# A change to a kernel

A Trainium2 kernel in raw Bass. Each change is traced through the code before it is run; then its result is given, and at the end why.

## The inputs

From the reference program:

~~~python
D_MODEL = 2048
BATCH = 1
SEQ = 256
DEPTH = 1
DEC_BATCH = 8
DEC_SEQ = 1
PAST_LEN = 2048
PAGE_SIZE = 128
A_GROUPS = 8
A_GROUP_DIM = D_MODEL // 16
A_WIDTH = A_GROUPS * A_GROUP_DIM
CHUNK = 128
B_HEADS = 8
B_HEAD_K = 128
B_HEAD_V = D_MODEL // 16
B_KW = B_HEADS * B_HEAD_K
B_VW = B_HEADS * B_HEAD_V
HGRN_CHUNK = 64
N_EXPERTS = 16
N_EXPERT_GROUPS = 4
EXPERTS_PER_GROUP = N_EXPERTS // N_EXPERT_GROUPS
TOP_K = 2
D_FF = D_MODEL // 2
ALPHA = (2.0 * DEPTH) ** 0.25
BETA = (8.0 * DEPTH) ** -0.25
LN_EPS = 1e-5
IN_COLS = 2 * A_WIDTH + 2 * B_KW + 2 * B_VW + 2 * D_MODEL
kernel_name = "hybrid_sgu_hgrn2_grouped_moe_deepnorm_step"
_drawn_inputs = setup_inputs
def setup_inputs(seed: int = 0) -> dict:
    key = jax.random.key(seed)
    ks = jax.random.split(key, 24)
    f32 = jnp.float32
    def nrm(k, shape, scale):
        return scale * jax.random.normal(k, shape, f32)
    return {
        "x_prompt": nrm(ks[0], (BATCH, SEQ, D_MODEL), 1.0),
        "x_sample": nrm(ks[1], (DEC_BATCH, DEC_SEQ, D_MODEL), 1.0),
        "state_hgrn": nrm(ks[2], (DEPTH, DEC_BATCH, B_HEADS, B_HEAD_K, B_HEAD_V), 0.5),
        "w_in": nrm(ks[3], (DEPTH, D_MODEL, IN_COLS), D_MODEL ** -0.5),
        "sgu_ln_g": 1.0 + nrm(ks[4], (DEPTH, A_WIDTH), 0.02),
        "sgu_ln_b": nrm(ks[5], (DEPTH, A_WIDTH), 0.02),
        "w_s": nrm(ks[6], (DEPTH, A_GROUPS, CHUNK, CHUNK), CHUNK ** -0.5),
        "b_s": 1.0 + nrm(ks[7], (DEPTH, A_GROUPS, CHUNK), 0.1),
        "lb_logits": nrm(ks[8], (DEPTH, B_KW), 0.5),
        "hgrn_norm_g": 1.0 + nrm(ks[9], (DEPTH, B_VW), 0.02),
        "w_out_a": nrm(ks[10], (DEPTH, A_WIDTH, D_MODEL), BETA * A_WIDTH ** -0.5),
        "w_out_b": nrm(ks[11], (DEPTH, B_VW, D_MODEL), BETA * B_VW ** -0.5),
        "w_o": nrm(ks[12], (DEPTH, D_MODEL, D_MODEL), BETA * D_MODEL ** -0.5),
        "ln1_g": 1.0 + nrm(ks[13], (DEPTH, D_MODEL), 0.02),
        "ln1_b": nrm(ks[14], (DEPTH, D_MODEL), 0.02),
        "router_w": nrm(ks[15], (D_MODEL, N_EXPERTS), D_MODEL ** -0.5),
        "router_b": nrm(ks[16], (N_EXPERTS,), 0.01),
        "w_gate": nrm(ks[17], (DEPTH, N_EXPERTS, D_MODEL, D_FF), D_MODEL ** -0.5),
        "w_up": nrm(ks[18], (DEPTH, N_EXPERTS, D_MODEL, D_FF), D_MODEL ** -0.5),
        "w_down": nrm(ks[19], (DEPTH, N_EXPERTS, D_FF, D_MODEL), BETA * D_FF ** -0.5),
        "ln2_g": 1.0 + nrm(ks[20], (DEPTH, D_MODEL), 0.02),
        "ln2_b": nrm(ks[21], (DEPTH, D_MODEL), 0.02),
    }
def setup_inputs(seed=0):
    import zlib
    import numpy as np
    out = dict(_drawn_inputs(seed))
    spreads = {}
    factors = {'sgu_ln_g': 22.142,
     'sgu_ln_b': 21.312,
     'hgrn_norm_g': 23.339,
     'ln2_g': 23.55,
     'ln2_b': 22.71,
     'router_b': 2.805,
     'b_s': 4.107}
    for name, (base, spread) in spreads.items():
        noise = np.random.default_rng([zlib.crc32(name.encode()), seed]).standard_normal(out[name].shape)
        drawn = base * np.exp(spread * noise) if base else spread * noise
        out[name] = __import__('jax').numpy.asarray(drawn.astype(out[name].dtype))
    for name, factor in factors.items():
        out[name] = (out[name] * factor).astype(out[name].dtype)
    return out
~~~

## The kernel

This version passes the check below. Parts that the changes do not touch are left out, as marked.

~~~python
from contextlib import ExitStack
import numpy as np
import concourse.bass as bass
from concourse import mybir
F32 = mybir.dt.float32
F32R = mybir.dt.float32r
I32 = mybir.dt.int32
ALU = mybir.AluOpType
ACT = mybir.ActivationFunctionType
AX = mybir.AxisListType
P = 128
D = 2048
NP_ = 256
NS = 8
T = NP_ + NS
KD = D // P
H = 8
W = H * P
FF = D // 2
E = 16
EG = 4
G4 = E // EG
CAP = 64
NOV = (2 * T) // CAP
NOVP = NOV // 2
NPAIR = E // 2
# ... lines 27 to 29 left out
SLOT = 4096
# ... lines 31 to 33 left out
N_IN = 80
# ... lines 35 to 40 left out
ONCE = 10
# ... lines 42 to 48 stand in the diff
def start_of(name):
    n = 0
    for g, _, k in GROUPS:
# ... lines 52 to 58 left out
def build(nc, x_t, w_in, ws_t, w00, b_s, lng, lnb, lbl, normg, state, woa, wob, wo, ln1g, ln1b, rw, rb,
          wg, wu, wd, ln2g, ln2b, y, st_p, st_s, v_s):
    with ExitStack() as ctx:
        def sem(name):
            return ctx.enter_context(nc.semaphore(name))
        HT = H * T
# ... lines 65 to 73 left out
        low, low_b = place("ring_low", [P, 4, SLOT])
        low_end, _ = place("low_end", [P, 2 * HT - SLOT])
        high, high_b = place("ring_high", [P, 4, SLOT])
        xt, xt_b = place("xt", [P, KD, T])
        reg_uv, uv_b = place("reg_uv", [P, 3 * HT])
        reg_pk, pk_b = place("reg_pk", [P, 2 * HT])
# ... lines 80 to 119 left out
        vi = fm(reg_uv, 0, H)
# ... lines 121 to 123 left out
        pcum = fm(reg_pk, 0, H)
        kf = fm(reg_pk, HT, H)
        ga = fm(reg_pk, 0, 2 * H)
        qf = fm(reg_qg, 0, H)
# ... lines 128 to 130 left out
        scum = up[:, 0:2048].rearrange("p (k t) -> p k t", t=NP_)
        sc = up[:, 2048:4096].rearrange("p (h a t) -> p h a t", a=2, t=P)
# ... lines 133 to 144 left out
        x1 = reg_uv[:, 3 * HT - 3 * D:3 * HT].rearrange("p (a c) -> p a c", c=D)
# ... lines 146 to 149 left out
        def by_four(bank):
            return bank.rearrange("t (p w) -> t w p", w=4)
# ... lines 152 to 158 stand in the diff
        hid = xtf[:, 0:512]
        hid_out = hid.rearrange("s (b w f) -> s b w f", b=2, w=2)
        def by_two(bank):
            return bank.rearrange("s (b f w) -> s b w f", b=2, w=2)
# ... lines 163 to 168 stand in the diff
        ones, _ = place("ones", [P, P])
        before = reg_qg[:, 2 * D:2 * D + P]
        quarter = before
        small, _ = place("small", [P, 648])
# ... lines 173 to 182 left out
        stat = take(90).rearrange("p (a n s) -> p a n s", a=3, s=6)
        mv = take(3 * 4).rearrange("p (a s) -> p a s", s=4)
# ... lines 185 to 196 left out
        own = take(2 * NS).rearrange("p (c b) -> p c b", b=NS)
        group_sum = take(E)
        assert at[0] <= 648, at
        pick, _ = place("pick", [P, 3, 2, CAP])
# ... lines 201 to 222 left out
        more, number, which, wtmp = (rtake(4 * E).rearrange("p (e b) -> p e b", b=4) for _ in range(4))
# ... lines 224 to 228 left out
        part1 = reg_pk[:, KD * P:KD * P + 3 * 512].rearrange("p (a c) -> p a c", c=512)
        osq = up[:, 2048:2048 + HT].rearrange("p (k t) -> p k t", t=T)
# ... lines 231 to 243 stand in the diff
        consts = sem("consts"); warm = sem("warm"); pool_chain = sem("pool_chain")
        gemm = sem("gemm"); act_evac = sem("act_evac"); dve_evac = sem("dve_evac")
        lb_exp = sem("lb_exp"); lb_sub = sem("lb_sub")
        f_ready = sem("f_ready"); logf = sem("logf"); k_ready = sem("k_ready")
        i_tr = sem("i_tr"); i_ev = sem("i_ev"); v_tr = sem("v_tr"); v_ev = sem("v_ev")
        lvl_exp = sem("lvl_exp"); lvl_z = sem("lvl_z"); lvl_mm = sem("lvl_mm"); lvl_cp = sem("lvl_cp"); lvl_up = sem("lvl_up")
# ... lines 250 to 256 left out
        h_tr = sem("h_tr"); h_ev = sem("h_ev"); l_var = sem("l_var"); l_std = sem("l_std"); l_inv = sem("l_inv"); l_shift = sem("l_shift"); x1_ready = sem("x1_ready"); res_mm = sem("res_mm"); res_ev = sem("res_ev")
        rw_ready = sem("rw_ready"); sums_mm = sem("sums_mm"); sums_ready = sem("sums_ready"); raw_mm = sem("raw_mm"); raw_ev = sem("raw_ev"); lg_mm = sem("lg_mm"); r_max = sem("r_max"); r_exp = sem("r_exp")
        sel_ready = sem("sel_ready"); rank_mm = sem("rank_mm"); count_mm = sem("count_mm"); plan_ready = sem("plan_ready")
        picked = sem("picked"); g_mm = sem("g_mm"); g_ev = sem("g_ev")
# ... lines 261 to 267 stand in the diff
        LEVEL_AT = [I0 + 4, V0 + 1, V0 + 5, V0 + 10, V0 + 15, V0 + 18, V0 + 21, V0 + 24]
# ... lines 269 to 279 left out
        def _(sp):
# ... lines 281 to 317 left out
            def expert_pair(i, experts, first=False, last=False):
                for m in range(ONCE if first else 0, UNITS):
# ... lines 320 to 324 left out
                    if last and m >= UNITS - 4:
                        q = m % 4
                        src = wd[experts[1], :, 512 * q:512 * q + 512].rearrange("(k p) n -> p k n", p=P)
# ... lines 328 to 333 left out
            expert_pair(NPAIR - 1, (E - 2, E - 1), last=True)
# ... lines 335 to 358 stand in the diff
            n = [0]
            def link(ins):
                n[0] += 1
                ins.then_inc(pool_chain, 1)
                pool.wait_ge(pool_chain, n[0])
# ... lines 364 to 366 left out
            pool.memset(eps, EPS)
# ... lines 368 to 374 stand in the diff
            link(pool.memset(valid, 1.0))
            link(pool.affine_select(out=valid[:, 2:3], in_=valid[:, 2:3], compare_op=ALU.is_ge, fill=0.0, base=NS - 1,
# ... lines 377 to 448 left out
            link(pool.memset(quarter, 0.0))
            for off in range(-3, 4):
# ... lines 451 to 456 stand in the diff
                pool.wait_ge(s_out[a], 16 * 2)
        @block.tensor
        def _(pe):
# ... lines 460 to 474 left out
                mm.then_inc(gemm, 1)
# ... lines 476 to 486 stand in the diff
                    pe.wait_ge(consts, 1)
                    pe.wait_ge(k_ready, 1)
# ... lines 489 to 501 stand in the diff
                        pe.wait_ge(i_ev, 6)
                    if lv == 2 and r < 3:
# ... lines 504 to 511 left out
                    mm.then_inc(lvl_mm, 1)
# ... lines 513 to 523 stand in the diff
                    pe.wait_ge(act_evac, I0 + 4)
                    transposes(i_tr, vi, 0, i_ev)
# ... lines 526 to 651 left out
            def to_tm(batch, js=range(4), done=True):
                for tt in range(3):
                    m = P if tt < 2 else NS
# ... lines 655 to 661 stand in the diff
                n = N_IN + N_OUT + j
# ... lines 663 to 672 left out
            to_tm(3, range(2, 3), done=False)
# ... lines 674 to 686 stand in the diff
            for s in range(2):
                mm = pe.matmul(psum[2][:, E * (s + 1):3 * E].rearrange("p (a e) -> p a e", e=E), ones[:, :],
                               sel[:, s:s + 1, :].broadcast_to([P, 2 - s, E]), start=False, stop=(s == 1))
            mm.then_inc(rank_mm, 1)
# ... lines 691 to 696 stand in the diff
# ... lines 697 to 702 left out
            def gather(p, parts):
                pe.wait_ge(picked, p + 1)
                pe.wait_ge(pick_ev, p)
                for r in parts:
# ... lines 707 to 713 stand in the diff
# ... lines 714 to 770 left out
            def down(i, a, gathered_next=True, first=False):
# ... lines 772 to 776 left out
                for q in range(4):
                    wt = unit(i, 12 * a + 8 + q, first).rearrange("p (k n) -> p k n", k=2)
                    for kk in range(2):
                        k = 2 * q + kk
                        for nn in range(4):
# ... lines 782 to 793 stand in the diff
                        pe.wait_ge(lob_dve, c - 1)
                    wt = by_block(unit(i, 20 + c))
                    for k in range(8):
# ... lines 797 to 805 stand in the diff
                mm.then_inc(sc_mm, 1)
            def scatter_last(i, c):
                if c < 3:
                    pe.wait_ge(lob_act, c + 1)
                    pe.wait_ge(lob_dve, c + 1)
# ... lines 811 to 816 stand in the diff
                    pe.matmul(psum[6 + tt][:, :], pick_t[:, P * tt:P * tt + P], ob[:, 512 * c:512 * c + 512], start=True, stop=True).then_inc(sc_mm, 1)
# ... lines 818 to 830 left out
            def pair(i, first=False, last=False, own=False):
                expert(i, 0, not first, last, first)
                if not first and not own:
                    scatter(i - 1)
                hid_transposed(i, 0)
                pick_transposed(i, first)
                down(i, 0, not last, first)
                expert(i, 1)
                if last:
                    down_last(i)
                else:
                    gather(i + 1, range(3))
                    hid_transposed(i, 1)
                    gather(i + 1, range(3, 4))
                    down(i, 1)
                    if own:
                        scatter(i)
            pe.wait_ge(picked, 1)
# ... lines 849 to 865 stand in the diff
            n = 0
            for name, _, tiles in GROUPS:
# ... lines 868 to 889 left out
            def exps(lv):
                if lv:
                    act.wait_ge(lvl_mm, 4 * (lv + 1))
                    act.wait_ge(lvl_up, lv)
                else:
# ... lines 895 to 902 stand in the diff
            for n in range(N_IN):
                name, j = evac_of[n]
                act.wait_ge(gemm, n + 1)
                src = psum[n % 4][:, 0:T]
# ... lines 907 to 988 left out
            def pair(i, last=False):
                for a in range(2):
                    act.wait_ge(w_used, i * UNITS + (W_FREE + 12 * a + 8))
                    if last and a:
                        act.activation(hid, psum[2][:, :], ACT.Silu).then_inc(silu, 1)
                    else:
                        act.activation(hid_out, by_two(psum[2 * a][:, :]), ACT.Silu).then_inc(silu, 1)
                    act.wait_ge(hid_tr, i * 2 + (a + 1))
                    act.copy(hidt.rearrange("p j f s -> p (j f s)"), psum[2 * a][:, :]).then_inc(hid_ev, 1)
                    if a == 0:
# ... lines 999 to 1004 stand in the diff
                            act.copy(ob[64:128, 512 * c:512 * c + 256], psum[4 + c % 2][0:64, 0:256]).then_inc(lob_act if c < 3 else ob_act, 1)
                    else:
                        act.wait_ge(w_used, i * UNITS + (W_FREE + 12 * a + 12))
                        act.copy(ob[64 * a:64 * a + 64, 0:512], psum[4][0:64, :])
                        act.copy(ob[64 * a:64 * a + 64, 512:1024], psum[4][64:128, :]).then_inc(ob_act, 1)
# ... lines 1010 to 1013 left out
            pairs = act.value_load(plan[0:1, 0:1], min_val=0, max_val=NOVP)
# ... lines 1015 to 1024 stand in the diff
            def link(ins):
                chain[0] += 1
                ins.then_inc(dve_chain, 1)
                dve.wait_ge(dve_chain, chain[0])
# ... lines 1029 to 1057 left out
            for h in range(H):
# ... lines 1059 to 1061 left out
                ins = dve.tensor_scalar(kf[:, h, :], kf[:, h, :], omlb[:, h:h + 1], None, ALU.mult)
            link(ins)
            link(dve.tensor_copy(fqk[:, 0, :, :], pcum[:, :, NP_:T]))
            dve.tensor_copy(fqk[:, 2, :, :], kf[:, :, NP_:T]).then_inc(f_ready, 1)
            lo_to(17)
# ... lines 1067 to 1081 stand in the diff
                    dve.copy_predicated(sc[:, 2 * r:2 * r + 2, :, :].rearrange("p h a t -> p (h a) t"),
                                        mask[:, lv + 1:lv + 2, :].bitcast(I32).broadcast_to([P, 4, P]),
                                        psum[4 + r][:, :].rearrange("p (h t) -> p h t", t=P)).then_inc(lvl_cp, 1)
                dve.wait_ge(lvl_cp, 4 * (lv + 2))
# ... lines 1086 to 1093 stand in the diff
                dve.wait_ge(lvl_up, lv + 1)
# ... lines 1095 to 1205 left out
            for r in range(Q_OUT):
# ... lines 1207 to 1218 left out
                for f in range(2):
# ... lines 1220 to 1222 left out
                    if r % 2 == 0:
                        ins = dve.tensor_tensor(ga[:, j, :], ga[:, j, :], psum[n % 4][:, 0:T], ALU.mult)
# ... lines 1225 to 1231 left out
                if r % 2 == 0 and r:
# ... lines 1233 to 1243 stand in the diff
                    dve.wait_ge(h_tr, 9 + 3 * half + tt + 1)
                    ins = dve.bn_stats(stat[0:m, tt, 3 + half, :], psum[4 + tt][0:m, 256 * half:256 * half + 256])
# ... lines 1246 to 1354 left out
            def out_part(i, c):
                dve.wait_ge(w_used, i * UNITS + (W_FREE + 20 + c + 1))
                dve.tensor_copy(ob[64:128, 512 * c + 256:512 * c + 512], psum[4 + c % 2][64:128, 0:256]).then_inc(lob_dve if c < 3 else ob_dve, 1)
            def add_part(i, c):
                for tt in range(2):
# ... lines 1360 to 1369 stand in the diff
                    dve.tensor_tensor(hid, hid, psum[3][:, :], ALU.mult).then_inc(hid_ready, 1)
# ... lines 1371 to 1403 left out
            def pair(i, last=False, own=False):
                weigh(i)
                if last:
                    for c in range(4):
                        residual(c)
                hidden(i, 0)
                if not own:
                    add_scattered(i - 1)
                if not last:
                    choose_next(i)
# ... lines 1414 to 1426 stand in the diff
                    if own:
                        add_scattered(i)
# ... lines 1429 to 1443 left out
            with dve.Fori(1, NPAIR - 1) as i:
                pair(i)
# ... lines 1446 to 1452 stand in the diff
                    pair(j + NPAIR, own=True)
                for tt in range(2):
                    for c in range(4):
                        dve.wait_ge(sc_ev, pairs * N_SC + NPAIR * N_SC)
# ... lines 1457 to 1508 stand in the diff
    from concourse.bass_utils import run_bass_kernel_spmd as run
# ... lines 1510 to 1528 left out
    for name, v in f32.items():
        arrays[name] = np.ascontiguousarray(v)
        args.append(nc.dram_tensor(name, arrays[name].shape, F32, kind="ExternalInput").ap())
    for name, shape in (("y", (T, D)), ("st_p", (H, P, P)), ("st_s", (NS, H, P, P)), ("v_rows", (NS, W))):
        args.append(nc.dram_tensor(name, shape, F32, kind="ExternalOutput").ap())
# ... lines 1534 to 1537 left out
~~~

## The check

Each version is built for the chip and then run in the instruction-level simulator with its race detector on. The run must end, and the outputs must be finite and agree with the reference within bounds. A version can fail by a data race, a semaphore race, a deadlock, NaN or inf, wrong values, a read of memory that it has not written, or a refusal by the build. The simulator fills memory that was never written with NaN and refuses most reads of bytes that still belong to an earlier tile.

## Change 1, to the kernel above

~~~diff
--- before.py
+++ after.py
@@ -42,7 +42,7 @@
 LEVELS = 8
 N_SC = 9
 WARM_UP = 15
-CUTS = (0, 2, 4, 6, 8, 12, 16)
+CUTS = (0, 2, 4, 6, 8, 10, 13, 16)
 CHUNKS = len(CUTS) - 1
 KEEP_WARM = 20
 FIRST = 3
@@ -152,7 +152,9 @@
         def in_four(out):
             return out.rearrange("t (w p) -> t w p", w=4)
         xg = reg_pk[:, 0:KD * P].rearrange("p (k s) -> p k s", s=P)
-        ln2p = low[:, 2, :].rearrange("p (a c) -> p a c", c=D)
+        ln2_gain = low[:, 1, 0:D]
+        scaled_acc = low[:, 2, :].rearrange("p (a c) -> p a c", c=D)
+        ln2_rows = reg_pk[:, KD * P:KD * P + 512]
         ln2q = low[:, 3, 0:1024].rearrange("p (a c) -> p a c", c=512)
         acc = reg_qg[:, 0:2 * D].rearrange("p (a c) -> p a c", c=D)
         xtf = xt[:, :, :].rearrange("p k t -> p (k t)")
@@ -163,6 +165,7 @@
         hidt = xtf[:, 512:1024].rearrange("p (j f s) -> p j f s", j=4, f=2)
         ob = xtf[:, 1024:1024 + D]
         once = {7: xtf[:, 0:SLOT], 9: reg_qg[:, 0:SLOT]}
+        shift_rows = xtf[:, 0:2 * P]
         acc_s = xtf[:, 1024 + D:1536 + D]
         pick_t = xtf[:, 1536 + D:1536 + D + 2 * P + 32]
         ident, _ = place("ident", [P, P])
@@ -231,13 +234,18 @@
         ostd = up[:, 5120:5120 + HT].rearrange("p (k t) -> p k t", t=T)
         def halves(buf, h, side):
             return buf[:, :, 0:NP_].rearrange("p k (b w x) -> p k b w x", w=2, x=h)[:, :, :, side, :]
+        def packed(h, side):
+            if h < 32:
+                return halves(z, h, side)
+            return z[:, :, P * side:P * side + P].rearrange("p k (b x) -> p k b x", x=h)
         def total(buf, h, side):
             return halves(buf, h, side)[:, :, :, h - 1:h].broadcast_to([P, H, NP_ // (2 * h), h])
         psum = [ctx.enter_context(nc.psum_tensor(f"bank{b}", [P, 512], F32)) for b in range(8)]
-        x_in = [sem(f"x_in{q}") for q in range(CHUNKS)]; side_in = sem("side_in"); par_in = sem("par_in"); ws_ready = sem("ws_ready"); ln1_in = sem("ln1_in"); router_in = sem("router_in")
+        x_in = [sem(f"x_in{q}") for q in range(CHUNKS - 1)]; side_in = sem("side_in"); par_in = sem("par_in"); ws_ready = sem("ws_ready"); ln1_in = sem("ln1_in"); router_in = sem("router_in")
         landed = [sem(f"landed{s}") for s in range(8)]
         w_used = sem("w_used"); once_in = {7: sem("once_in7"), 9: sem("once_in9")}
-        first_in = [sem(f"first_in{c}") for c in range(CHUNKS)]; first_hi = sem("first_hi"); first_lo = sem("first_lo")
+        x_in.append(once_in[7])
+        first_in = [sem(f"first_in{c}") for c in range(CHUNKS - 1)] + [once_in[9]]; first_hi = sem("first_hi"); first_lo = sem("first_lo")
         raw_in = [sem(f"raw_in{s}") for s in range(4)]; hi_ready = sem("hi_ready"); lo_ready = sem("lo_ready")
         xh_ready = sem("xh_ready"); xl_ready = sem("xl_ready"); yh_ready = sem("yh_ready"); yl_ready = sem("yl_ready")
         m_sum = sem("m_sum"); mh_ready = sem("mh_ready"); ml_ready = sem("ml_ready"); x_again_in = sem("x_again_in")
@@ -261,7 +269,7 @@
         silu = sem("silu"); hid_ready = sem("hid_ready"); hid_tr = sem("hid_tr"); hid_ev = sem("hid_ev")
         ob_act = sem("ob_act"); ob_dve = sem("ob_dve"); weighted = sem("weighted"); pick_tr = sem("pick_tr"); pick_ev = sem("pick_ev")
         sc_mm = sem("sc_mm"); sc_ev = sem("sc_ev")
-        ln2_in = sem("ln2_in"); ln2q_in = sem("ln2q_in"); quarter_ready = sem("quarter_ready"); s_part = sem("s_part"); s_avg = sem("s_avg"); y_shift = sem("y_shift"); lob_act = sem("lob_act"); lob_dve = sem("lob_dve"); acc_new = sem("acc_new"); y_mul = sem("y_mul"); again = sem("again"); y_ready = sem("y_ready"); ys_ready = sem("ys_ready"); y_out = sem("y_out")
+        rows_in = sem("rows_in"); gain_mm = sem("gain_mm"); gain_ev = sem("gain_ev"); xg_ready = sem("xg_ready"); shift_ready = sem("shift_ready"); shift_mm = sem("shift_mm"); shift_ev = sem("shift_ev"); rank_two = sem("rank_two"); ya_ready = sem("ya_ready"); ln2q_in = sem("ln2q_in"); quarter_ready = sem("quarter_ready"); s_part = sem("s_part"); s_avg = sem("s_avg"); lob_act = sem("lob_act"); lob_dve = sem("lob_dve"); again = sem("again"); y_ready = sem("y_ready"); ys_ready = sem("ys_ready"); y_out = sem("y_out")
         zeroed = sem("zeroed"); dve_chain = sem("dve_chain")
         I0, V0, U0, GA0, GB0 = (start_of(s) for s in ("i", "v", "u", "ga", "gb"))
         DIAG_AT, I_TR_AT, V_TR_AT = I0 + 1, (I0 + 5, V0), (V0 + 4, V0 + 8)
@@ -335,24 +343,30 @@
             sp.wait_ge(plan_ready, 1)
             pairs = sp.value_load(plan[0:1, 0:1], min_val=0, max_val=NOVP)
             with sp.If(pairs > 0):
+                sp.wait_ge(gain_ev, 4)
+                sp.wait_ge(xg_ready, 7)
                 with sp.Fori(0, pairs) as j:
                     e0 = sp.value_load(plan[0:1, bass.ds(j * 2 + 1, 1)], min_val=0, max_val=E - 1)
                     e1 = sp.value_load(plan[0:1, bass.ds(j * 2 + 2, 1)], min_val=0, max_val=E - 1)
                     expert_pair(j + NPAIR, (e0, e1))
             sp.wait_ge(w_used, pairs * UNITS + ((NPAIR - 1) * UNITS + W_FREE + 19))
             for a, par in enumerate((ln2g, ln2b)):
-                sp.dma_start(ln2p[:, a, :], par.partition_broadcast(P)).then_inc(ln2_in, 16)
-            for a, par in enumerate((ln2g, ln2b)):
                 for nn in range(4):
                     sp.dma_start(ln2q[32 * nn:32 * nn + 32, a, :], par[512 * nn:512 * nn + 512].partition_broadcast(32)).then_inc(ln2q_in, 16)
-            for tt in range(2):
-                for c in range(4):
-                    sp.wait_ge(y_ready, 4 * tt + c + 1)
-                    sp.dma_start(y[P * tt:P * tt + P, 512 * c:512 * c + 512], acc[:, tt, 512 * c:512 * c + 512]).then_inc(y_out, 16)
-                if tt == 0:
-                    sp.wait_ge(ys_ready, 1)
-                    for nn in range(4):
-                        sp.dma_start(y[2 * P:2 * P + NS, 512 * nn:512 * nn + 512], acc_s[32 * nn:32 * nn + NS, :]).then_inc(y_out, 16)
+            def store(tt, c, made):
+                sp.wait_ge(ya_ready if tt else y_ready, made)
+                sp.dma_start(y[P * tt:P * tt + P, 512 * c:512 * c + 512], acc[:, tt, 512 * c:512 * c + 512]).then_inc(y_out, 16)
+            store(0, 0, 1)
+            store(1, 1, 1)
+            store(1, 2, 2)
+            store(0, 1, 2)
+            store(1, 0, 3)
+            store(0, 2, 3)
+            store(0, 3, 4)
+            store(1, 3, 4)
+            sp.wait_ge(ys_ready, 1)
+            for nn in range(2):
+                sp.dma_start(y[2 * P:2 * P + NS, 512 * nn:512 * nn + 512], acc_s[32 * nn:32 * nn + NS, :]).then_inc(y_out, 16)
             sp.wait_ge(y_out, 16 * 12)
         @block.gpsimd
         def _(pool):
@@ -368,7 +382,7 @@
             link(pool.memset(mask[:, :, :], 0.0))
             pool.affine_select(out=mask[:, 0, :], in_=mask[:, 0, :], compare_op=ALU.not_equal, fill=1.0, base=0,
                                pattern=[[-1, P]], channel_multiplier=1)
-            for lv in range(7):
+            for lv in range(5):
                 h = 1 << lv
                 pool.affine_select(out=mask[:, 1 + lv, :], in_=mask[:, 1 + lv, :], compare_op=ALU.is_ge, fill=1.0, base=0,
                                    pattern=[[-h, P // h], [0, h]], channel_multiplier=1)
@@ -451,6 +465,10 @@
                 link(pool.affine_select(out=quarter, in_=quarter, compare_op=ALU.not_equal, fill=0.25, base=32 * off,
                                         pattern=[[-1, P]], channel_multiplier=1))
             pool.nop().then_inc(quarter_ready, 1)
+            pool.wait_ge(hid_ready, 2 * NPAIR - 1)
+            for c in range(4):
+                for a, par in enumerate((ln2g, ln2b)):
+                    pool.dma_start(ln2_rows[32 * c + a:32 * c + a + 1, :], par[512 * c:512 * c + 512].unsqueeze(0)).then_inc(rows_in, 16)
             pool.wait_ge(outs, 16)
             pool.wait_ge(vs_out, 16)
             for a in range(4):
@@ -476,11 +494,13 @@
             def transposes(done, src, batch, evacuated):
                 if batch:
                     pe.wait_ge(evacuated, 3)
-                for tt in range(3):
-                    m = P if tt < 2 else NS
+                for tt in range(2):
                     for j in range(4):
-                        mm = pe.transpose(psum[4 + tt][0:m, P * j:P * (j + 1)], src[:, 4 * batch + j, P * tt:P * tt + m], ident[:, :])
+                        mm = pe.transpose(psum[4 + tt][:, P * j:P * (j + 1)], src[:, 4 * batch + j, P * tt:P * tt + P], ident[:, :])
                     mm.then_inc(done, 1)
+                for j in range(4):
+                    mm = pe.matmul(psum[6][32 * j:32 * j + NS, 0:P], src[:, 4 * batch + j, 2 * P:2 * P + NS], ident[:, :], start=True, stop=True)
+                mm.then_inc(done, 1)
             def level(lv):
                 if lv < 0:
                     a, b = kf, qf
@@ -489,13 +509,13 @@
                 else:
                     a, b = z, z
                     pe.wait_ge(lvl_z, lv + 1)
-                if lv == 7:
+                if lv >= 5:
                     for h in range(H):
                         if h % 4 == 0:
-                            pe.wait_ge(lvl_cp, 4 * 7 + h // 4 + 1)
+                            pe.wait_ge(lvl_cp, 4 * lv + 2 * (h // 4) + (1 if lv == 5 else 2))
                         mm = pe.matmul(psum[4 + h // 4][:, P * (h % 4):P * (h % 4 + 1)], z[:, h, 0:P], z[:, h, P:2 * P], start=True, stop=True)
                         if h % 4 == 3:
-                            mm.then_inc(lvl_mm, 1)
+                            mm.then_inc(lvl_mm, 1 if lv == 7 else 2)
                     return
                 for r in range(4):
                     if lv == 1 and r < 3:
@@ -513,11 +533,13 @@
             def v_transposes(batch):
                 pe.wait_ge(act_evac, V0 + 4 * batch + 4)
                 pe.wait_ge(lvl_cp, 4 * (3 if batch == 0 else 4))
-                for tt in range(3):
-                    m = P if tt < 2 else NS
+                for tt in range(2):
                     for j in range(4):
-                        mm = pe.transpose(psum[4 + tt][0:m, P * j:P * (j + 1)], vi[:, 4 * batch + j, P * tt:P * tt + m], ident[:, :])
+                        mm = pe.transpose(psum[4 + tt][:, P * j:P * (j + 1)], vi[:, 4 * batch + j, P * tt:P * tt + P], ident[:, :])
                     mm.then_inc(v_tr, 1)
+                for j in range(4):
+                    mm = pe.matmul(psum[6][32 * j:32 * j + NS, 0:P], vi[:, 4 * batch + j, 2 * P:2 * P + NS], ident[:, :], start=True, stop=True)
+                mm.then_inc(v_tr, 1)
             def side(n):
                 if n == I_TR_AT[0]:
                     pe.wait_ge(lvl_cp, 8)
@@ -655,7 +677,10 @@
                     if batch:
                         pe.wait_ge(h_ev, 3 * (batch - 1) + tt + 1)
                     for j in js:
-                        mm = pe.transpose(psum[4 + tt][0:m, P * j:P * (j + 1)], xt[:, 4 * batch + j, P * tt:P * tt + m], ident[:, :])
+                        if tt == 2 and batch < 3:
+                            mm = pe.matmul(psum[6][32 * j:32 * j + NS, 0:P], xt[:, 4 * batch + j, 2 * P:2 * P + NS], ident[:, :], start=True, stop=True)
+                        else:
+                            mm = pe.transpose(psum[4 + tt][0:m, P * j:P * (j + 1)], xt[:, 4 * batch + j, P * tt:P * tt + m], ident[:, :])
                     if done:
                         mm.then_inc(h_tr, 1)
             for j in range(KD):
@@ -674,13 +699,16 @@
             pe.wait_ge(dve_evac, N_OUT + KD)
             to_tm(3, range(3, 4))
             raw_logits(3).then_inc(raw_mm, 1)
+            def fill(times):
+                for _ in range(times):
+                    pe.matmul(psum[1][:, 0:P], ones[:, :], ones[:, :], start=True, stop=True)
+            fill(2)
             pe.wait_ge(raw_ev, 1)
             for tt in range(3):
                 m = P if tt < 2 else NS
                 mm = pe.matmul(psum[0][0:m, E * tt:E * (tt + 1)], lg_fm[:, P * tt:P * tt + m], group_sum, start=True, stop=True)
             mm.then_inc(lg_mm, 1)
-            for _ in range(KEEP_WARM):
-                pe.matmul(psum[1][:, 0:P], ones[:, :], ones[:, :], start=True, stop=True)
+            fill(KEEP_WARM)
             pe.wait_ge(sel_ready, 1)
             pe.wait_ge(consts, 2)
             pe.matmul(psum[2][:, 0:3 * E], before[:, :], sel.rearrange("p a e -> p (a e)"), start=True, stop=False)
@@ -691,6 +719,7 @@
             for s in range(3):
                 mm = pe.matmul(psum[3][:, 0:E], ones[:, :], sel[:, s, :], start=(s == 0), stop=(s == 2))
             mm.then_inc(count_mm, 1)
+            fill(2)
             def gather_part(p, r):
                 b = psum[7 - r % 2]
                 pe.wait_ge(g_ev, p * 4 + (r + 1))
@@ -707,7 +736,7 @@
                     gather_part(p, r)
             def unit(i, m, first=False):
                 if first and m in once:
-                    pe.wait_ge(once_in[m], 16)
+                    pe.wait_ge(once_in[m], 32)
                     return once[m]
                 if first and m < ONCE:
                     pe.wait_ge(landed[first_slot(m)], 16)
@@ -782,12 +811,19 @@
                             mm = pe.matmul(psum[4 + nn // 2][64 * (nn % 2):64 * (nn % 2) + 64, :], hidt[:, k % 4, k // 4, :],
                                            wt[:, kk, 512 * nn:512 * nn + 512], start=(k == 0), stop=(k == 7))
                     mm.then_inc(w_used, 1)
+            def gain_out():
+                for c in range(4):
+                    rows = slice(32 * c, 32 * c + 2)
+                    mm = pe.matmul(psum[c if c < 2 else 4 + c][:, :], ident[rows, 32 * c:32 * c + 1].broadcast_to([2, P]), ln2_rows[rows, :], start=True, stop=True)
+                return mm
             def down_last(i):
+                pe.wait_ge(rows_in, 16 * 8)
+                pe.wait_ge(pick_ev, i + 1)
+                gain_out().then_inc(gain_mm, 1)
                 hid_transposed(i, 1)
                 pe.wait_ge(hid_ev, i * 2 + 2)
                 pe.wait_ge(ob_act, i * 2 + 2)
                 pe.wait_ge(ob_dve, i * 2 + 2)
-                pe.wait_ge(pick_ev, i + 1)
                 for c in range(4):
                     if c >= 2:
                         pe.wait_ge(lob_act, c - 1)
@@ -797,9 +833,9 @@
                         for half in range(2):
                             mm = pe.matmul(psum[4 + c % 2][64 * half:64 * half + 64, 0:256], hidt[:, k % 4, k // 4, :],
                                            wt[:, k, 256 * half:256 * half + 256], start=(k == 0), stop=(k == 7))
+                        if c and k == 3:
+                            scatter_last(i, c - 1)
                     mm.then_inc(w_used, 1)
-                    if c:
-                        scatter_last(i, c - 1)
                 scatter_last(i, 3)
                 for nn in range(4):
                     mm = pe.matmul(psum[4][32 * nn:32 * nn + 32, :], pick_t[:, 2 * P:2 * P + 32], ob[:, 512 * nn:512 * nn + 512], start=True, stop=True)
@@ -811,6 +847,8 @@
                 else:
                     pe.wait_ge(ob_act, i * 2 + 3)
                     pe.wait_ge(ob_dve, i * 2 + 3)
+                if c == 0:
+                    pe.wait_ge(gain_ev, 4)
                 for tt in range(2):
                     if c:
                         pe.wait_ge(sc_ev, i * N_SC + 2 * (c - 1) + tt + 1)
@@ -849,17 +887,55 @@
             pair(0, first=True)
             with pe.Fori(1, NPAIR - 1) as i:
                 pair(i)
-            pair(NPAIR - 1, last=True)
+            def sample_average(n):
+                pe.wait_ge(s_part, n + 1)
+                pe.matmul(psum[0][:, n:n + 1], quarter, mv[:, 2, n:n + 1], start=True, stop=True).then_inc(s_avg, 1)
+            def norm_bank(tt, c):
+                return psum[(0, 1, 2, 4)[c] if tt == 0 else (5, 6, 7, 3)[c]]
+            def carried(c, ready):
+                pe.wait_ge(xg_ready, ready)
+                pe.matmul(norm_bank(1, c)[:, :], ident[:, :], scaled_acc[:, 1, 512 * c:512 * c + 512], start=True, stop=False)
+            def shifted(tt, c):
+                rows = slice(32 * c, 32 * c + 2)
+                pe.matmul(norm_bank(tt, c)[:, :], shift_rows[rows, P * tt:P * tt + P], ln2_rows[rows, :], start=(tt == 0), stop=True).then_inc(rank_two, 1)
+            def last_norm(made):
+                carried(0, made + 2)
+                pe.wait_ge(sc_ev, (NPAIR - 1) * N_SC + 8)
+                carried(1, made + 4)
+                pe.wait_ge(shift_ready, 1)
+                for tt in range(2):
+                    coef = stat[:, 0, 4, 0:2] if tt == 0 else mv[:, 1, 0:3:2]
+                    for c in range(4):
+                        mm = pe.matmul(psum[0][32 * c:32 * c + 2, P * tt:P * tt + P], coef, ident[:, :], start=True, stop=True)
+                mm.then_inc(shift_mm, 1)
+                carried(2, made + 5)
+                pe.wait_ge(shift_ev, 1)
+                shifted(0, 0)
+                shifted(1, 1)
+                shifted(1, 2)
+                pe.wait_ge(sc_ev, NPAIR * N_SC)
+                shifted(0, 3)
+                shifted(1, 0)
+                shifted(0, 1)
+                shifted(0, 2)
+                pe.wait_ge(quarter_ready, 1)
+                pe.wait_ge(y_ready, 1)
+                sample_average(0)
+                carried(3, made + 7)
+                sample_average(1)
+                shifted(1, 3)
             pe.wait_ge(plan_ready, 1)
             pairs = pe.value_load(plan[0:1, 0:1], min_val=0, max_val=NOVP)
-            with pe.If(pairs > 0):
+            pair(NPAIR - 1, last=True)
+            with pe.If(pairs < 1):
+                last_norm(0)
+            with pe.Else():
                 gather(NPAIR, range(4))
                 with pe.Fori(0, pairs) as j:
                     pair(j + NPAIR, own=True)
-            pe.wait_ge(quarter_ready, 1)
-            for n in range(2):
-                pe.wait_ge(s_part, n + 1)
-                pe.matmul(psum[n][:, 0:1], quarter, mv[:, 2, n:n + 1], start=True, stop=True).then_inc(s_avg, 1)
+                pe.wait_ge(sc_ev, pairs * N_SC + NPAIR * N_SC)
+                gain_out().then_inc(gain_mm, 1)
+                last_norm(7)
         @block.scalar
         def _(act):
             evac_of = {}
@@ -895,8 +971,8 @@
                     act.wait_ge(logf, 1)
                     act.wait_ge(zeroed, 1)
                 h = 1 << lv
-                act.activation(halves(z, h, 1), halves(pcum, h, 1), ACT.Exp).then_inc(lvl_exp, 1)
-                act.activation(halves(z, h, 0), halves(scum, h, 0), ACT.Exp).then_inc(lvl_exp, 1)
+                act.activation(packed(h, 1), halves(pcum, h, 1), ACT.Exp).then_inc(lvl_exp, 1)
+                act.activation(packed(h, 0), halves(scum, h, 0), ACT.Exp).then_inc(lvl_exp, 1)
             func = {"q": ACT.Silu, "i": ACT.Copy, "v": ACT.Gelu_apprx_tanh, "u": ACT.Gelu_apprx_tanh, "g": ACT.Silu,
                     "ga": ACT.Sigmoid, "gb": ACT.Sigmoid}
             dest = {"q": qf, "i": vi, "v": vi, "u": u, "g": gf, "ga": ga, "gb": gb}
@@ -999,6 +1075,9 @@
                         act.wait_ge(pick_tr, i + 1)
                         act.copy(pick_t, psum[7][:, 0:2 * P + 32]).then_inc(pick_ev, 1)
                     if last and a:
+                        act.wait_ge(gain_mm, 1)
+                        for c in range(4):
+                            act.copy(ln2_gain[:, 512 * c:512 * c + 512], psum[c if c < 2 else 4 + c][:, :]).then_inc(gain_ev, 1)
                         act.activation(spare[:, 2:3], eps, ACT.Sqrt)
                         for c in range(4):
                             act.wait_ge(w_used, i * UNITS + (W_FREE + 20 + c + 1))
@@ -1015,10 +1094,22 @@
             with act.If(pairs > 0):
                 with act.Fori(0, pairs) as j:
                     pair(j + NPAIR)
+                act.wait_ge(gain_mm, 2)
+                for c in range(4):
+                    act.copy(ln2_gain[:, 512 * c:512 * c + 512], psum[c if c < 2 else 4 + c][:, :]).then_inc(gain_ev, 1)
+                act.wait_ge(again, 3)
             act.wait_ge(l_var, 3)
             act.activation(mv[:, 0:2, 2], mv[:, 0:2, 1], ACT.Sqrt, bias=eps).then_inc(l_std, 1)
+            act.wait_ge(shift_mm, 1)
+            act.copy(shift_rows[0:98, :], psum[0][0:98, 0:2 * P]).then_inc(shift_ev, 1)
+            for made, c in ((2, 1), (3, 2), (5, 0), (8, 3)):
+                act.wait_ge(rank_two, made)
+                act.activation(acc[:, 1, 512 * c:512 * c + 512], psum[(5, 6, 7, 3)[c]][:, :], ACT.Identity, scale=mv[:, 1, 3:4]).then_inc(ya_ready, 1)
             act.wait_ge(l_var, 4)
             act.activation(mv[:, 2, 2:3], mv[:, 2, 1:2], ACT.Sqrt, bias=eps).then_inc(l_std, 1)
+            act.wait_ge(ys_ready, 1)
+            for nn in range(2, 4):
+                act.dma_start(y[2 * P:2 * P + NS, 512 * nn:512 * nn + 512], acc_s[32 * nn:32 * nn + NS, :]).then_inc(y_out, 16)
         @block.vector
         def _(dve):
             chain = [0]
@@ -1067,15 +1158,30 @@
             dve.wait_ge(act_evac, 16)
             dve.tensor_copy(fqk[:, 1, :, :], qf[:, :, NP_:T]).then_inc(k_ready, 1)
             def evac_tm(tr, ev, dst, batch):
-                for tt in range(3):
-                    m = P if tt < 2 else NS
+                for tt in range(2):
                     dve.wait_ge(tr, 3 * batch + tt + 1)
-                    dve.tensor_copy(dst[0:m, tt, 512 * batch:512 * batch + 512], psum[4 + tt][0:m, :]).then_inc(ev, 1)
+                    dve.tensor_copy(dst[:, tt, 512 * batch:512 * batch + 512], psum[4 + tt][:, :]).then_inc(ev, 1)
+                dve.wait_ge(tr, 3 * batch + 3)
+                for j in range(4):
+                    at_col = 512 * batch + P * j
+                    ins = dve.tensor_copy(dst[0:NS, 2, at_col:at_col + P], psum[6][32 * j:32 * j + NS, 0:P])
+                ins.then_inc(ev, 1)
             def copies(lv):
                 if lv == 7:
                     for r in range(2):
                         dve.wait_ge(lvl_mm, 4 * 8 + r + 1)
                         dve.tensor_copy(scx[:, 4 * r:4 * r + 4, :], psum[4 + r][:, :].rearrange("p (h t) -> p h t", t=P)).then_inc(lvl_cp, 1)
+                    return
+                if lv >= 5:
+                    x = 1 << lv
+                    for r in range(2):
+                        dve.wait_ge(lvl_mm, 4 * (lv + 1) + 2 * r + 2)
+                        for n in range(P // x):
+                            tt, first = divmod(2 * x * n, P)
+                            ins = dve.tensor_copy(sc[first:first + x, 4 * r:4 * r + 4, tt, first + x:first + 2 * x],
+                                                  psum[4 + r][x * n:x * n + x, :].rearrange("p (h t) -> p h t", t=P)[:, :, x * n:x * n + x])
+                        ins.then_inc(lvl_cp, 2)
+                    dve.wait_ge(lvl_cp, 4 * (lv + 2))
                     return
                 for r in range(4):
                     dve.wait_ge(lvl_mm, 4 * (lv + 1) + r + 1)
@@ -1086,8 +1192,8 @@
             def decay(lv, n):
                 h = 1 << lv
                 dve.wait_ge(lvl_exp, 2 * lv + 2)
-                dve.tensor_tensor(halves(z, h, 1), halves(z, h, 1), halves(qf, h, 1), ALU.mult)
-                dve.tensor_tensor(halves(z, h, 0), halves(z, h, 0), halves(kf, h, 0), ALU.mult).then_inc(lvl_z, 1)
+                dve.tensor_tensor(packed(h, 1), packed(h, 1), halves(qf, h, 1), ALU.mult)
+                dve.tensor_tensor(packed(h, 0), packed(h, 0), halves(kf, h, 0), ALU.mult).then_inc(lvl_z, 1)
                 lo_to(n + 4)
                 link(dve.tensor_tensor(halves(scum, h, 0), halves(scum, h, 0), total(pcum, h, 1), ALU.add))
                 dve.tensor_tensor(halves(pcum, h, 1), halves(pcum, h, 1), total(pcum, h, 0), ALU.add).then_inc(lvl_up, 1)
@@ -1233,11 +1339,17 @@
                     merged_lo(r // 2 - 1)
             merged_lo(Q_OUT // 2 - 1)
             def h_tm(batch):
-                for tt in range(3):
-                    m = P if tt < 2 else NS
+                for tt in range(2):
                     dve.wait_ge(h_tr, 3 * batch + tt + 1)
-                    dve.bn_stats(stat[0:m, tt, batch, :], psum[4 + tt][0:m, :])
-                    dve.tensor_copy(in_four(x1[0:m, tt, 512 * batch:512 * batch + 512]), by_four(psum[4 + tt][0:m, :])).then_inc(h_ev, 1)
+                    dve.bn_stats(stat[:, tt, batch, :], psum[4 + tt][:, :])
+                    dve.tensor_copy(in_four(x1[:, tt, 512 * batch:512 * batch + 512]), by_four(psum[4 + tt][:, :])).then_inc(h_ev, 1)
+                dve.wait_ge(h_tr, 3 * batch + 3)
+                rows = x1[0:NS, 2, 512 * batch:512 * batch + 512]
+                for j in range(4):
+                    ins = dve.tensor_copy(in_four(rows)[:, :, 32 * j:32 * j + 32], by_four(psum[6][32 * j:32 * j + NS, 0:P]))
+                ins.then_inc(h_ev, 1)
+                dve.wait_ge(h_ev, 3 * batch + 3)
+                dve.bn_stats(stat[0:NS, 2, batch, :], rows)
             def last_stats(half):
                 for tt in range(3):
                     m = P if tt < 2 else NS
@@ -1360,10 +1472,12 @@
                     part = acc[:, tt, 512 * c:512 * c + 512]
                     dve.wait_ge(sc_mm, i * N_SC + (2 * c + tt + 1))
                     dve.tensor_tensor(part, part, psum[6 + tt][:, :], ALU.add).then_inc(sc_ev, 1)
-                for tt in range(2):
-                    dve.wait_ge(sc_ev, i * N_SC + (2 * c + tt + 1))
-                    ins = dve.bn_stats(stat[:, tt, c, :], acc[:, tt, 512 * c:512 * c + 512])
-                return ins
+            def stats_part(i, tt, c):
+                dve.wait_ge(sc_ev, i * N_SC + (2 * c + tt + 1))
+                return dve.bn_stats(stat[:, tt, c, :], acc[:, tt, 512 * c:512 * c + 512])
+            def gain_part(tt, c):
+                cols = slice(512 * c, 512 * c + 512)
+                dve.tensor_tensor(scaled_acc[:, tt, cols], acc[:, tt, cols], ln2_gain[:, cols], ALU.mult).then_inc(xg_ready, 1)
             def hidden(i, a, last=False):
                 dve.wait_ge(silu, i * 2 + (a + 1))
                 if last:
@@ -1414,13 +1528,31 @@
                 result(i, 0)
                 hidden(i, 1, last)
                 if last:
+                    dve.memset(stat[:, 0, 4, 1:2], 1.0)
                     out_part(i, 0)
-                    for c in range(3):
-                        out_part(i, c + 1)
+                    for c in range(4):
                         add_part(i, c)
-                    link(add_part(i, 3))
-                    dve.wait_ge(sc_mm, i * N_SC + N_SC)
-                    dve.tensor_tensor(acc_s, acc_s, psum[4][:, :], ALU.add).then_inc(sc_ev, 1)
+                        ins = stats_part(i, 0, c)
+                        if c < 3:
+                            dve.wait_ge(gain_ev, 4)
+                        if c < 2:
+                            out_part(i, c + 1)
+                            stats_part(i, 1, c)
+                            gain_part(0, c)
+                            gain_part(1, c)
+                        elif c == 2:
+                            dve.wait_ge(sc_ev, i * N_SC + 2 * c + 2)
+                            gain_part(1, c)
+                            out_part(i, c + 1)
+                            stats_part(i, 1, c)
+                            gain_part(0, c)
+                        else:
+                            link(stats_part(i, 1, c))
+                    for tt in range(2):
+                        dve.bn_aggr(mv[:, tt, 0:2], stat[:, tt, 0:4, :].rearrange("p n s -> p (n s)")).then_inc(l_var, 1)
+                    dve.wait_ge(l_var, 3)
+                    dve.tensor_scalar(mv[:, 1, 0:1], mv[:, 1, 0:1], -1.0, None, ALU.mult)
+                    gain_part(1, 3)
                 else:
                     take_gathered(i + 1)
                     result(i, 1)
@@ -1446,7 +1578,51 @@
             pair(NPAIR - 1, last=True)
             dve.wait_ge(plan_ready, 1)
             pairs = dve.value_load(plan[0:1, 0:1], min_val=0, max_val=NOVP)
-            with dve.If(pairs > 0):
+            ms = mv[:, 2, :]
+            def sample_add():
+                dve.wait_ge(sc_mm, NPAIR * N_SC)
+                dve.tensor_tensor(acc_s, acc_s, psum[4][:, :], ALU.add).then_inc(sc_ev, 1)
+            def scaled(c, made):
+                cols = slice(512 * c, 512 * c + 512)
+                dve.wait_ge(rank_two, made)
+                dve.scalar_tensor_tensor(out=acc[:, 0, cols], in0=scaled_acc[:, 0, cols], scalar=mv[:, 0, 3:4], in1=psum[(0, 1, 2, 4)[c]][:, :],
+                                         op0=ALU.mult, op1=ALU.add).then_inc(y_ready, 1)
+            def last_norm(own):
+                dve.wait_ge(l_std, 2)
+                link(dve.reciprocal(mv[:, 0:2, 3], mv[:, 0:2, 2]))
+                dve.scalar_tensor_tensor(out=stat[:, 0, 4, 0:1], in0=mv[:, 0, 0:1], scalar=-1.0, in1=mv[:, 0, 3:4], op0=ALU.mult, op1=ALU.mult).then_inc(shift_ready, 1)
+                if own:
+                    sample_add()
+                    dve.wait_ge(sc_ev, NPAIR * N_SC)
+                else:
+                    dve.wait_ge(sc_ev, pairs * N_SC + NPAIR * N_SC)
+                link(dve.bn_stats(stat[:, 2, 0, :], acc_s))
+                dve.bn_aggr(ms[:, 0:2], stat[:, 2, 0, :]).then_inc(s_part, 1)
+                gain_part(0, 3)
+                dve.wait_ge(xg_ready, 8 if own else 15)
+                scaled(0, 1)
+                scaled(1, 6)
+                dve.wait_ge(s_part, 1)
+                dve.wait_ge(s_avg, 1)
+                link(dve.tensor_tensor(ms[:, 2:3], ms[:, 0:1], psum[0][:, 0:1], ALU.subtract))
+                link(dve.tensor_tensor(ms[:, 2:3], ms[:, 2:3], ms[:, 2:3], ALU.mult))
+                dve.tensor_tensor(ms[:, 1:2], ms[:, 1:2], ms[:, 2:3], ALU.add).then_inc(s_part, 1)
+                scaled(2, 7)
+                scaled(3, 4)
+                dve.wait_ge(s_avg, 2)
+                dve.tensor_copy(ms[:, 0:1], psum[0][:, 0:1])
+                dve.tensor_copy(ms[:, 1:2], psum[0][:, 1:2]).then_inc(l_var, 1)
+                dve.wait_ge(l_std, 3)
+                link(dve.reciprocal(ms[:, 3:4], ms[:, 2:3]))
+                dve.wait_ge(ln2q_in, 16 * 8)
+                link(dve.scalar_tensor_tensor(out=acc_s, in0=acc_s, scalar=ms[:, 0:1], in1=ln2q[:, 0, :], op0=ALU.subtract, op1=ALU.mult))
+                dve.scalar_tensor_tensor(out=acc_s, in0=acc_s, scalar=ms[:, 3:4], in1=ln2q[:, 1, :], op0=ALU.mult, op1=ALU.add).then_inc(ys_ready, 1)
+            so_far = chain[0]
+            with dve.If(pairs < 1):
+                last_norm(True)
+            with dve.Else():
+                chain[0] = so_far
+                sample_add()
                 choose(NPAIR)
                 take_gathered(NPAIR)
                 with dve.Fori(0, pairs) as j:
@@ -1457,52 +1633,14 @@
                         ins = dve.bn_stats(stat[:, tt, c, :], acc[:, tt, 512 * c:512 * c + 512])
                 ins.then_inc(again, 1)
                 dve.wait_ge(again, 1)
-            ms = mv[:, 2, :]
-            for tt in range(2):
-                dve.bn_aggr(mv[:, tt, 0:2], stat[:, tt, 0:4, :].rearrange("p n s -> p (n s)")).then_inc(l_var, 1)
-            dve.wait_ge(sc_ev, pairs * N_SC + NPAIR * N_SC)
-            link(dve.bn_stats(stat[:, 2, 0, :], acc_s))
-            dve.bn_aggr(ms[:, 0:2], stat[:, 2, 0, :]).then_inc(s_part, 1)
-            dve.wait_ge(l_std, 2)
-            link(dve.reciprocal(mv[:, 0:2, 3], mv[:, 0:2, 2]))
-            dve.wait_ge(ln2_in, 32)
-            def centred(n):
-                tt, c = divmod(n, 4)
-                cols = slice(512 * c, 512 * c + 512)
-                dve.scalar_tensor_tensor(out=acc[:, tt, cols], in0=acc[:, tt, cols], scalar=mv[:, tt, 0:1], in1=ln2p[:, 0, cols],
-                                         op0=ALU.subtract, op1=ALU.mult).then_inc(y_mul, 1)
-            def scaled(n):
-                tt, c = divmod(n, 4)
-                cols = slice(512 * c, 512 * c + 512)
-                dve.wait_ge(y_mul, n + 1)
-                dve.scalar_tensor_tensor(out=acc[:, tt, cols], in0=acc[:, tt, cols], scalar=mv[:, tt, 3:4], in1=ln2p[:, 1, cols],
-                                         op0=ALU.mult, op1=ALU.add).then_inc(y_ready, 1)
-            centred(0)
-            dve.wait_ge(s_part, 1)
-            dve.wait_ge(s_avg, 1)
-            centred(1)
-            link(dve.tensor_tensor(ms[:, 2:3], ms[:, 0:1], psum[0][:, 0:1], ALU.subtract))
-            scaled(0)
-            link(dve.tensor_tensor(ms[:, 2:3], ms[:, 2:3], ms[:, 2:3], ALU.mult))
-            centred(2)
-            dve.tensor_tensor(ms[:, 1:2], ms[:, 1:2], ms[:, 2:3], ALU.add).then_inc(s_part, 1)
-            scaled(1)
-            centred(3)
-            scaled(2)
-            dve.wait_ge(s_avg, 2)
-            dve.tensor_copy(ms[:, 0:1], psum[0][:, 0:1])
-            dve.tensor_copy(ms[:, 1:2], psum[1][:, 0:1]).then_inc(l_var, 1)
-            scaled(3)
-            centred(4)
-            dve.wait_ge(l_std, 3)
-            link(dve.reciprocal(ms[:, 3:4], ms[:, 2:3]))
-            dve.wait_ge(ln2q_in, 16 * 8)
-            link(dve.scalar_tensor_tensor(out=acc_s, in0=acc_s, scalar=ms[:, 0:1], in1=ln2q[:, 0, :], op0=ALU.subtract, op1=ALU.mult))
-            dve.scalar_tensor_tensor(out=acc_s, in0=acc_s, scalar=ms[:, 3:4], in1=ln2q[:, 1, :], op0=ALU.mult, op1=ALU.add).then_inc(ys_ready, 1)
-            for n in range(5, 8):
-                centred(n)
-                scaled(n - 1)
-            scaled(7)
+                for tt in range(2):
+                    dve.bn_aggr(mv[:, tt, 0:2], stat[:, tt, 0:4, :].rearrange("p n s -> p (n s)")).then_inc(again, 1)
+                dve.wait_ge(again, 3)
+                dve.tensor_scalar(mv[:, 1, 0:1], mv[:, 1, 0:1], -1.0, None, ALU.mult)
+                dve.wait_ge(gain_ev, 8)
+                for tt, c in ((0, 0), (1, 0), (0, 1), (1, 1), (1, 2), (0, 2), (1, 3)):
+                    gain_part(tt, c)
+                last_norm(False)
 def kernel(**inputs):
     import numpy as np
     import concourse.bacc as bacc
~~~

### Trace

1. Hunks, in order.
   - CUTS goes to seven chunks.
   - New views: `ln2_gain` (low slot 1), `scaled_acc` (low slot 2), `ln2_rows` (reg_pk 2048:2560), `shift_rows` (xtf 0:256), and `packed`.
   - The last `x_in` and `first_in` alias `once_in[7]` and `once_in[9]`, whose unit wait becomes 32.
   - SP: two waits before the extra pairs, fewer parameter loads, a new store order.
   - Pool: mask levels 5 and 6 are dropped, and eight row DMAs are added on `rows_in`.
   - PE: sample transposes become four matmuls in psum[6]. Levels 5 and 6 use banks 4 and 5. `fill`, `gain_out` and an earlier `scatter_last` are added, and `last_norm` is branched.
   - ACT: packed exps, gain copies, the shift copy, half of the norm, and two stores.
   - DVE: block copies, sample evacuation, reordered statistics, `gain_part`, and a branched `last_norm`.

2. Shared DMA semaphores. Could a chunk wait be met by the later weight load? `once[7]` overwrites xt and `once[9]` overwrites reg_qg, so those loads belong after the old contents are used. One x or first-weight DMA plus one unit DMA gives 16+16=32. The issuing lines are left out, so only the printed wait can be matched.

3. Packed levels. At lv 5, x=32 and n=0..3 give (tt, first) = (0,0), (0,64), (1,0), (1,64). PSUM rows and columns 32n hold keys 64n..64n+31 and queries 64n+32..64n+63. The destination `sc[first:first+x, ..., first+x:first+2*x]` matches. At lv 6, x=64, tt=n and first=0, which also match. Starts are 0, 32, 64 or 96. At lv 7 `packed` equals the old halves. Masks 6 and 7 have no printed reader now.

4. Counts for the levels. Level 4 brings lvl_cp to 21..24. Level 5 waits 21 (bank 4 free) and 23 (bank 5 needs 22). Its two increments of 2 on lvl_mm give 26 and 28, and the copies wait `4*(lv+1)+2*r+2` = 26, 28. Level 6 waits lvl_cp 26 and 28, then lvl_mm reaches 30 and 32. Level 7 waits 30 and 32, and its copies wait 33 and 34. ACT's `4 * (lv + 1)` still means the earlier level finished. The Trainium skill gives compute increments as 1; whether a step of 2 is refused is not shown, and every count assumes it works.

5. Sample transposes. Each matmul writes psum[6][32j:32j+8, 0:128]. Do four `start=True` clears harm each other? They lie in four quadrants, and by the Trainium skill's PSUM page the clear is per bank and quadrant. PE matmuls complete in order, so the one increment covers all four. DVE reads only the eight written rows per quadrant. In `h_tm`, by_four of a 128-wide block gives p=32 and fills positions 32j..32j+31 of each w. `bn_stats` over the permuted row follows `dve.wait_ge(h_ev, 3 * batch + 3)`. Batch 3 keeps the transpose form that `last_stats` reads.

6. `fill(2)` now runs before raw_ev into psum[1]. Does it destroy raw logits? Their bank is not printed. GEMM rotates banks 0..3 while raw logits run by batch, so bank 1 would be an odd home. `pe.wait_ge(dve_evac, N_OUT + KD)` stands before it for the GEMM readers. The printed lines show no clash.

7. `ln2_rows`. Pool waits hid_ready 15, the first half of the last pair, which DVE raises after part1's last use. Eight DMAs of 16 meet `rows_in` 128. `gain_out` takes ident rows 32c and 32c+1 at column 32c, so the weights are (1,0) and each output row is the gain. Row tiles 0, 32, 64, 96 write four separate banks 0, 1, 6, 7. Banks 0 and 1 were consumed before the first down, and bank 7 is covered by the moved `pick_ev` wait. Bank 6 was drained with sc_ev of the previous scatter, though that wait is left out.

8. Low slots. Does `ln2_gain` in slot 1 overwrite live weights? ACT waits gain_mm, after PE's unit 19. The old threshold +19 frees slots 2 and 3, which suits unit 18 in slot 3, 17 in slot 2, 16 in slot 1 and 20..23 in 5, 6, 7, 0. The mapping is left out but consistent. For extra pairs, SP waits gain_ev 4 and xg_ready 7. DVE makes exactly 2+2+2+1=7 gain parts, so neither writer nor reader remains there.

9. `down_last` order. Unit 1 at k=3 calls `scatter_last(i,0)`, needing lob 1, made after unit 0. It waits gain_ev 4 before banks 6 and 7. DVE then adds, and `out_part(1)` waits for unit 1. Unit 2 scatters part 1 after lob 2 and the earlier sc_ev; unit 3 likewise. Part 3 waits ob 3 after its unit. No wait closes a circle. The interleaved writes hit banks 6 and 7, not the accumulating 4 or 5.

10. `xg_ready` order in the normal branch: (0,0), (1,0), (0,1), (1,1), (1,2), (0,2), (1,3) = 1..7. `carried` waits 2, 4, 5, 7 for tt=1 c=0..3, all correct. Else repeats that order as 8..14, with waits 9, 11, 12, 14. The last part, (0,3), is 8 or 15, as DVE waits.

11. Shift values. Row block 0 uses (-mean*rstd, 1), so gain*acc*rstd plus the PSUM sum is right. Block 1 uses (-mean, std) and ACT scales by rstd, also right. stat slot 4 is set to 1.0, and its other column is ready through `shift_ready`. ACT copies psum[0][0:98]. Are the gap rows never written? `gain_out` filled bank 0 in all 128 rows, so they hold finite old data. `shift_rows` lies over hid, whose last PE reader precedes shift_mm.

12. rank_two order: (0,0), (1,1), (1,2), (0,3), (1,0), (0,1), (0,2), (1,3). DVE waits 1, 6, 7, 4 and ACT waits 2, 3, 5, 8 for the matching pieces. Banks: 5 is free after ob; 6 and 7 after sc_ev 71; 4 after sc_ev 72; 2 and 3 after the hidden work. ACT's shift read of bank 0 ends at `shift_ev`, and DVE's at y_ready 1, before sample_average. Its second start clears bits, not column 0's data.

13. Deadlock at the tail? `sample_add` runs after shift_ready and only needs sc_mm 72, already issued. PE waits y_ready 1 after issuing seven shifts, and s_part 2 needs s_avg 1 and, of the shifts, only rank_two 6. ACT reaches l_var 4 (1+2+1) after rank_two 8. The Else branch counts its aggregates on `again` (1+2=3) and leaves l_var alone. `chain[0] = so_far` matches one branch running.

14. Stores. y_ready 1..4 is c=0,1,2,3; ya_ready 1..4 is c=1,2,0,3. SP's list agrees with both. y_out gets 8+2 from SP and 2 from ACT, twelve DMAs, as waited. ACT overwrites acc block 1 only after statistics and gain reads, ordered through shift_ready and xg_ready.

15. No fault is established. The riskiest new access is ACT's write of `ln2_gain` into a ring slot; `act.wait_ge(gain_mm, 1)`, with SP's gain_ev and xg_ready waits, closes it. Remaining doubt lies in the increments of 2, the unseen bank of raw logits, and the hidden DMA counts behind 32. The forecast is a pass.

Verdict before the run: it passes the check (chance of passing: 80 in 100).

### Result

The version passed the check. It also gave the right result on a Trainium2 chip.

## Why change 1 passed

A near version failed with a data race:

~~~text
RaceCondition: Single-core race (core 0)
READ(reg_qg_55) without proper synchronization with prior op WRITE(reg_qg_55) which is DVE instruction #996, but this READ is only synchronized with DVE instructions through #995.
Prior Instruction I-11142 : DVE TensorTensor wait:S[sc_mm]>=69 out=[dt.float32@reg_qg_55_set+3072:[[4224, 128], [1, 512]]] in=[dt.float32@reg_qg_55_set+3072:[[4224, 128], [1, 512]], dt.float32@bank7_set:[[512, 128], [1, 512]]] op=AluOpType.add  update:S[sc_ev]++1
[cut]
~~~

From that version to this one:

~~~diff
--- before.py
+++ after.py
@@ -1542,4 +1542,5 @@
                             gain_part(1, c)
                         elif c == 2:
+                            dve.wait_ge(sc_ev, i * N_SC + 2 * c + 2)
                             gain_part(1, c)
                             out_part(i, c + 1)
~~~

The tightest place is the last pair at `c == 2`. There `gain_part(1, c)` was moved ahead of `stats_part(i, 1, c)`, so it reads `acc[:, 1, 1024:1536]` soon after `add_part` writes it on the same engine. `stats_part(i, 0, c)` waits only for sc_ev 7·9+5 = 68, the tt=0 add. The tt=1 add raises sc_ev to 69, and `dve.wait_ge(sc_ev, i * N_SC + 2 * c + 2)` waits for exactly that.

The near version lacks this line. Its message names a TensorTensor add waiting `sc_mm`>=69 and writing reg_qg_55 from 3072, which is 2048+1024, the tt=1, c=2 part. The later read was synchronized only through DVE instruction #995, and the add is #996. The message's reader is cut off; it is likely the multiply in `gain_part(1, 2)`.

For c 0 and 1, `stats_part(i, 1, c)` stands before the gain parts and carries the same wait. For c 3 it precedes `gain_part(1, 3)`. The kernel before the change waited before each `bn_stats` and had no gain read there.

The deciding rule comes from the message and the Trainium skill's VectorE page: program order, DRAIN included, does not make a same-engine read after write safe. Whether the near version misreads on a chip is not run.

The trace in hindsight. The pass was reached by counts that hold: step 10 puts (1,2) fifth on `xg_ready`, and steps 9, 12 and 13 close the cross-engine order. Step 10 never asked what orders that early read of `acc` after its add, so the most fragile place went unexamined, and step 15 named `ln2_gain` instead. The result settles the doubt of step 4 about increments of 2 on `lvl_mm` and `lvl_cp`, and that of step 2 about the total of 32. Step 6 on the raw logits bank, step 7 on bank 6 and step 8 on the slot mapping rested on left-out lines or a guess.

To carry over. When a VectorE read is moved ahead of the instruction whose wait covered its operand, recount which semaphore value the reader has actually waited for, even if the writer is on the same engine.
